# A change to a kernel

A Trainium2 kernel in Tile for eight cores. Each change is traced through the code before it is run; then its result is given, and at the end why.

## The inputs

From the reference program:

~~~python
D_MODEL = 1024
BATCH = 1
SEQ = 2048
DEPTH = 1
CHUNK = 64
N_MIXERS = 4
EXPAND = 2
D_INNER = EXPAND * D_MODEL
EPS = 1e-6
CONV_K = 31
FOX_HEAD_DIM = 128
FOX_HEADS = D_INNER // FOX_HEAD_DIM
QUERY_BLOCK = 128
GLA_HEADS = 4
GLA_KEY_DIM = D_INNER // 2
GLA_DK = GLA_KEY_DIM // GLA_HEADS
GLA_DV = D_INNER // GLA_HEADS
GLA_GATE_RANK = 16
GLA_GATE_NORM = 16.0
LRU_CONV_K = 4
LRU_BLOCKS = 16
LRU_BLOCK_W = D_INNER // LRU_BLOCKS
LRU_C = 8.0
kernel_name = "hybrid_interleaved_conv_fox_gla_rglru"
_drawn_inputs = setup_float32
def setup_float32(seed: int = 0) -> dict:
    key = jax.random.key(0)
    ks = iter(jax.random.split(key, 40))
    f32 = jnp.float32
    def nrm(shape, scale):
        return jax.random.normal(next(ks), shape, f32) * scale
    def gain(shape):
        return 1.0 + nrm(shape, 0.01)
    n0, n1, n2, n3 = _count(0), _count(1), _count(2), _count(3)
    E, D = D_INNER, D_MODEL
    a0 = jax.random.uniform(next(ks), (n3, E), f32, 0.9, 0.999)
    s = a0 ** (1.0 / LRU_C)
    lam = jnp.log(s) - jnp.log1p(-s)
    return {
        "x": nrm((BATCH, SEQ, D), 1.0),
        "norm_g": gain((DEPTH, D)),
        "final_g": gain((D,)),
        "conv_w_in": nrm((n0, D, 3 * E), D ** -0.5),
        "conv_w_dw": nrm((n0, CONV_K, E), CONV_K ** -0.5),
        "conv_b_dw": nrm((n0, E), 0.02),
        "conv_ln_g": gain((n0, E)),
        "conv_ln_b": nrm((n0, E), 0.02),
        "conv_w_out": nrm((n0, E, D), E ** -0.5),
        "fox_w_in": nrm((n1, D, 4 * E + FOX_HEADS), D ** -0.5),
        "fox_b_f": 2.0 + nrm((n1, FOX_HEADS), 0.5),
        "fox_w_out": nrm((n1, E, D), E ** -0.5),
        "gla_w_in": nrm((n2, D, 2 * GLA_KEY_DIM + 2 * E), D ** -0.5),
        "gla_w_g1": nrm((n2, D, GLA_GATE_RANK), D ** -0.5),
        "gla_w_g2": nrm((n2, GLA_GATE_RANK, GLA_KEY_DIM), GLA_GATE_RANK ** -0.5),
        "gla_b_g": nrm((n2, GLA_KEY_DIM), 0.02),
        "gla_gn_g": gain((n2, GLA_DV)),
        "gla_w_out": nrm((n2, E, D), E ** -0.5),
        "lru_w_in": nrm((n3, D, 2 * E), D ** -0.5),
        "lru_w_conv": nrm((n3, LRU_CONV_K, E), LRU_CONV_K ** -0.5),
        "lru_b_conv": nrm((n3, E), 0.02),
        "lru_w_a": nrm((n3, LRU_BLOCKS, LRU_BLOCK_W, LRU_BLOCK_W), LRU_BLOCK_W ** -0.5),
        "lru_b_a": nrm((n3, E), 0.02),
        "lru_w_x": nrm((n3, LRU_BLOCKS, LRU_BLOCK_W, LRU_BLOCK_W), LRU_BLOCK_W ** -0.5),
        "lru_b_x": nrm((n3, E), 0.02),
        "lru_lam": lam,
        "lru_w_out": nrm((n3, E, D), E ** -0.5),
    }
def setup_float32(seed=0):
    import zlib
    import numpy as np
    out = dict(_drawn_inputs(seed))
    spreads = {}
    factors = {'norm_g': 24.663,
     'final_g': 200.0,
     'conv_b_dw': 46.43,
     'conv_ln_g': 200.0,
     'conv_ln_b': 129.333}
    for name, (base, spread) in spreads.items():
        noise = np.random.default_rng([zlib.crc32(name.encode()), seed]).standard_normal(out[name].shape)
        drawn = base * np.exp(spread * noise) if base else spread * noise
        out[name] = __import__('jax').numpy.asarray(drawn.astype(out[name].dtype))
    for name, factor in factors.items():
        out[name] = (out[name] * factor).astype(out[name].dtype)
    return out
def setup_inputs():
    return {k: jnp.asarray(v).astype(jnp.bfloat16) for k, v in setup_float32(0).items()}
~~~

## The kernel

This version passes the check below.

~~~python
import concourse.bass as bass
import concourse.tile as tile
from concourse import mybir
from concourse.libnrt import ArmIdentity, CoreAddress, get_dma_mask_from_physical
from concourse.masks import make_identity
from concourse.replica_groups import logical_to_physical_core_id
F32 = mybir.dt.float32
BF16 = mybir.dt.bfloat16
ALU = mybir.AluOpType
ACT = mybir.ActivationFunctionType
GROUPS = [list(range(8))]
D = 1024
E = 2048
K = 31
EPS = 1e-6
def input_shard_spec():
    all8 = ("core_a", "core_b", "hbm")
    return {
        "conv_w_dw": (None, None, all8),
        "conv_b_dw": (None, all8),
    }
def kernel(tc: tile.TileContext, ins: dict, outs: list) -> None:
    nc = tc.nc
    x, w_in, w_out = ins["x"], ins["conv_w_in"], ins["conv_w_out"]
    w_dw, b_dw = ins["conv_w_dw"], ins["conv_b_dw"]
    out = outs[0]
    pid = nc.sync.partition_id()
    def after(dma, inst, why):
        tc.add_manual_dep(
            dma.ins, inst.ins.name,
            mybir.DependencyInfo(mybir.DependencyClass.Sync, mybir.DependencyReason.DATA), reason=why,
        )
    with (
        tc.tile_pool(name="const", bufs=1) as cp,
        tc.tile_pool(name="work", bufs=2) as wp,
        tc.tile_pool(name="ps_ab", bufs=3, space=bass.MemoryType.PSUM) as ps_ab,
        tc.tile_pool(name="ps_co", bufs=3, space=bass.MemoryType.PSUM) as ps_co,
        tc.tile_pool(name="ps_m", bufs=2, space=bass.MemoryType.PSUM) as ps_m,
    ):
        xo = cp.tile([128, 2, D], BF16, name="xo")
        for h in range(2):
            nc.sync.dma_start(out=xo[:, h, :], in_=x[0, bass.ds(pid * 128 + h * 1024, 128), :])
        gbr = cp.tile([32, 128], BF16, name="gbr")
        gnr = cp.tile([8, 128], BF16, name="gnr")
        nc.scalar.dma_start(out=gnr[:], in_=ins["norm_g"][0].rearrange("(a p) -> a p", p=128))
        w_in_k = w_in[0].rearrange("(k p) n -> p k n", p=128)
        w_out_k = w_out[0].rearrange("(k p) n -> p k n", p=128)
        wg = cp.tile([128, 8, E], BF16, name="wg")
        wab = cp.tile([128, 8, 2, 256], BF16, name="wab", tag="wab")
        wo = cp.tile([128, 16, D], BF16, name="wo")
        def load_wab(g):
            return nc.sync.dma_start(out=wab[:, :, g, :], in_=w_in_k[:, :, bass.ds(pid * 256 + g * E, 256)])
        def load_wg(lo, hi):
            return nc.sync.dma_start(out=wg[:, :, lo:hi], in_=w_in_k[:, :, 2 * E + lo : 2 * E + hi])
        load_wg(0, 256)
        load_wab(1)
        load_wg(256, 512)
        order = tc.manual_schedule(engines={mybir.EngineType.PE, mybir.EngineType.Pool})
        order.__enter__()
        head = tc.manual_schedule(engines={mybir.EngineType.DVE, mybir.EngineType.Activation})
        head.__enter__()
        mhalf = cp.tile([128, 1], F32, name="mhalf")
        nc.vector.memset(mhalf[:], -0.5)
        zw = wp.tile([128, 512], BF16, name="zw", tag="v")
        nc.vector.memset(zw[:], 0.0)
        ident = cp.tile([128, 128], BF16, name="ident")
        make_identity(nc, ident[:])
        tri = wp.tile([128, 128], BF16, name="tri", tag="t1", bufs=4)
        nc.gpsimd.memset(tri[:], 0.5)
        nc.gpsimd.affine_select(
            out=tri[:], in_=tri[:], compare_op=ALU.is_ge, fill=0.0, base=0, pattern=[[1, 128]], channel_multiplier=-1
        )
        onesb = cp.tile([128, 128], BF16, name="onesb")
        nc.vector.memset(onesb[:], 1.0)
        V = cp.tile([128, 64], BF16, name="V")
        nc.vector.memset(V[:], 0.0)
        warm = cp.tile([128, 1], F32, name="warm")
        nc.scalar.activation(warm[:], mhalf[:], ACT.Silu)
        wdw = cp.tile([32, 256], BF16, name="wdw")
        nc.scalar.dma_start(out=wdw[0:K, :], in_=w_dw[0])
        pw = ps_ab.tile([128, 512], F32, name="pw", tag="ab")
        def keep_warm(n):
            for i in range(n):
                nc.tensor.matmul(pw[:], lhsT=zw[:, 0:128], rhs=zw[:], start=True, stop=True)
        keep_warm(9)
        pgb = ps_m.tile([128, 8], BF16, name="pgb", tag="m")
        nc.tensor.transpose(pgb[:], gnr[:], ident[0:8, 0:8])
        gb = cp.tile([128, 40], F32, name="gb")
        keep_warm(9)
        W = cp.tile([128, 2, 64, 128], BF16, name="W")
        def zero_w(eng, i):
            return eng.memset(W[:, i // 4, (i % 4) * 16 : (i % 4) * 16 + 16, :].bitcast(F32), 0.0)
        for i in range(4):
            zero_w(nc.gpsimd, i)
        big = cp.tile([128, 4, 64], BF16, name="bigp")
        idq = ident[:].rearrange("p (c j) -> p c j", c=4)
        nc.vector.tensor_copy(big[:, :, 2:34], idq)
        nc.vector.tensor_copy(big[:, :, 34:64], idq[:, :, 0:30])
        nc.vector.tensor_copy(big[:, :, 0:2], idq[:, :, 30:32])
        pm = cp.tile([128, 32, 4, 32], BF16, name="pm", tag="vT")
        ba = big[:]
        nc.vector.tensor_copy(pm[:], bass.AP(ba.tensor, ba.offset + 1, [ba.ap[0], (1, 32), (64, 4), (1, 32)]))
        for i in range(4, 5):
            zero_w(nc.vector, i)
        def rstd_of(ms, add, tag):
            r = wp.tile([128, 1], F32, name="rs_" + tag, tag="rs_" + tag)
            ms2 = wp.tile([128, 1], F32, name="ms_" + tag, tag="ms_" + tag)
            nc.vector.tensor_scalar(ms2[:], ms, add, None, ALU.add)
            nc.gpsimd.tensor_tensor(out=r[:], in0=ms2[:], in1=mhalf[:], op=ALU.pow)
            return r
        def w_taps(blk):
            pes = []
            for q16 in range(2):
                pe = ps_co.tile([128, 16, 32], F32, name="pe", tag="co")
                pes.append(pe)
                for qq in range(16):
                    q = q16 * 16 + qq
                    nc.tensor.matmul(
                        pe[:, qq, :], lhsT=pm[:, 31 - q].rearrange("p c j -> p (c j)"),
                        rhs=V[:, blk * 32 : blk * 32 + 32], start=True, stop=True,
                    )
            return pes
        def w_fill(blk, pes):
            Em = wp.tile([128, 2, 32, 32], BF16, name="Em", tag="Em", bufs=1)
            for q16 in range(2):
                qs = slice(q16 * 16, q16 * 16 + 16)
                for m in range(2):
                    nc.vector.tensor_tensor(
                        out=Em[:, m, :, qs],
                        in0=pes[q16][:].rearrange("p q j -> p j q"),
                        in1=mask[:, m, qs].unsqueeze(1).to_broadcast([128, 32, 16]),
                        op=ALU.mult,
                    )
            for cg in range(4):
                ps = slice(cg * 32, cg * 32 + 32)
                dst = W[ps, :, blk * 32 : blk * 32 + 32, cg * 32 : cg * 32 + 32]
                if cg < 3:
                    nc.vector.tensor_copy(dst, Em[ps])
                else:
                    nc.scalar.activation(dst, Em[ps], ACT.Copy)
        hno = cp.tile([128, 2, 2, 8, 64], BF16, name="hno")
        hnb = [cp.tile([128, 2, 8, 512], BF16, name=f"hnb{h}", tag=f"hna{h}") for h in range(2)]
        hna = [[hnb[h][:, c] for c in range(2)] for h in range(2)]
        ya = [[cp.tile([128, 8, 128], BF16, name=f"ya{h}{b}") for b in range(2)] for h in range(2)]
        ys = [[cp.tile([128, 8, 128], BF16, name=f"ys{h}{b}", tag=f"ys{h}{b}") for b in range(2)] for h in range(2)]
        early = tc.collective(
            replica_groups=GROUPS,
            shared_outs=[t[:] for t in hnb] + [t[:] for p in ya for t in p],
            sems=8,
        )
        cc = early.__enter__()
        def send(i, dst, src, **pattern):
            inc = cc.remote_dma_broadcast_einops(dst, src, remote_sem=cc.sems[i], **pattern)
            cc.wait_inc(cc.sems[i], inc, acquire=[dst])
        rx = []
        def row_sums(h):
            sq = wp.tile([128, D], BF16, name="sq", tag="sq", bufs=1)
            ss = wp.tile([128, 2], F32, name="ss", tag="ss")
            nc.scalar.activation(
                sq[:, 0:512], xo[:, h, 0:512], ACT.Square, scale=1.0 / 32.0, accum_out=ss[:, 0:1]
            )
            nc.vector.scalar_tensor_tensor(
                sq[:, 512:1024], xo[:, h, 512:1024], 1.0 / D, xo[:, h, 512:1024], ALU.mult, ALU.mult,
                accum_out=ss[:, 1:2],
            )
            nc.vector.tensor_scalar(ss[:, 1:2], ss[:, 1:2], EPS, None, ALU.add)
            return ss
        ss0 = row_sums(0)
        rx.append(rstd_of(ss0[:, 0:1], ss0[:, 1:2], "x"))
        ss1 = row_sums(1)
        nc.scalar.dma_start(out=gbr[0:16, :], in_=ins["conv_ln_g"][0].rearrange("(a p) -> a p", p=128))
        nc.scalar.dma_start(out=gbr[16:32, :], in_=ins["conv_ln_b"][0].rearrange("(a p) -> a p", p=128))
        bbc = cp.tile([128, 256], BF16, name="bbc")
        nc.scalar.dma_start(out=bbc[:], in_=b_dw[0:1, :].to_broadcast([128, 256]))
        pts = []
        sg = cp.tile([128, 2, 2, 8, 128], BF16, name="sg")
        def gate(cb, hs):
            pg = ps_m.tile([128, 2, 128], F32, name="pg", tag="m")
            n = len(hs)
            for k in range(8):
                nc.tensor.matmul(
                    pg[:, 0:n, :], lhsT=wg[:, k, cb * 128 : cb * 128 + 128],
                    rhs=hno[:, hs[0] : hs[0] + n, :, k, :], start=(k == 0), stop=(k == 7),
                )
            nc.scalar.activation(sg[:, hs[0] : hs[0] + n, cb % 2, cb // 2, :], pg[:, 0:n, :], ACT.Silu)
        def scale_rows(h):
            hn = wp.tile([128, D], BF16, name="hn", tag="hn")
            nc.vector.tensor_scalar(hn[:], xo[:, h, :], rx[h][:], None, ALU.mult)
            pt = ps_m.tile([128, 8, 128], BF16, name="pt", tag="m")
            pts.append(pt)
            if h == 0:
                nc.vector.tensor_copy(gb[:, 32:40], pgb[:])
            for k in range(8):
                nc.tensor.transpose(pt[:, k, :], hn[:, k * 128 : (k + 1) * 128], ident[:])
        def share_rows(h):
            for c in range(2):
                cp_hn = nc.vector.tensor_tensor(
                    out=hno[:, h, c], in0=pts[h][:, :, c * 64 : c * 64 + 64],
                    in1=gb[:, 32:40].unsqueeze(2).to_broadcast([128, 8, 64]), op=ALU.mult,
                )
                send(h * 2 + c, hna[h][c], hno[:, h, c].rearrange("p k t -> p (k t)"), repeat="R p f -> S p R f")
                if h == 0 and c == 0:
                    after(load_wab(0), cp_hn, "first gather first")
        scale_rows(0)
        rx.append(rstd_of(ss1[:, 0:1], ss1[:, 1:2], "x"))
        keep_warm(5)
        share_rows(0)
        for cb in range(2):
            gate(cb, [0])
        scale_rows(1)
        mask = cp.tile([128, 2, 32], BF16, name="mask")
        for cg in range(4):
            ps = slice(cg * 32, cg * 32 + 32)
            nc.vector.tensor_copy(
                V[cg * 32 : cg * 32 + K, :].rearrange("k (b j) -> k b j", b=2),
                wdw[0:K, :].rearrange("k (b c j) -> k b c j", b=2, c=4)[:, :, cg, :],
            )
            nc.vector.tensor_copy(mask[ps, 0, :], tri[ps, cg * 32 : cg * 32 + 32])
        nc.vector.tensor_scalar(mask[:, 1, :], mask[:, 0, :], -1.0, 0.5, ALU.mult, ALU.add)
        pes0 = w_taps(0)
        share_rows(1)
        biasT = cp.tile([128, 2, 32], BF16, name="biasT")
        for cg in range(4):
            ps = slice(cg * 32, cg * 32 + 32)
            nc.vector.tensor_copy(biasT[ps], bbc[ps, :].rearrange("k (b c j) -> k b c j", b=2, c=4)[:, :, cg, :])
        identf = cp.tile([128, 128], F32, name="identf")
        nc.vector.tensor_copy(identf[:], ident[:])
        for cb in range(2, 4):
            gate(cb, [0])
        for cb in range(4):
            gate(cb, [1])
        pgb2 = ps_m.tile([128, 32], BF16, name="pgb2", tag="m")
        nc.tensor.transpose(pgb2[:], gbr[:], ident[0:32, 0:32])
        for i in range(5, 8):
            zero_w(nc.vector, i)
        w_fill(0, pes0)
        nc.vector.tensor_copy(gb[:, 0:32], pgb2[:])
        pid_v = nc.vector.partition_id()
        head.__exit__(None, None, None)
        vT = cp.tile([128, 2, 65, 32], BF16, name="vT", tag="vT")
        nc.vector.memset(vT[:, :, 0, :], 0.0)
        tanhs = []
        def ab(h, blk, c):
            hr = hna[h][c].rearrange("p r (k t) -> p k r t", k=8)
            pa = ps_ab.tile([128, 512], F32, name="pa", tag="ab")
            pb = ps_ab.tile([128, 512], F32, name="pb", tag="ab")
            for g, pp in ((1, pb), (0, pa)):
                for k in range(8):
                    nc.tensor.matmul(
                        pp[:], lhsT=wab[:, k, g, blk * 128 : blk * 128 + 128],
                        rhs=hr[:, k], start=(k == 0), stop=(k == 7),
                    )
            th = wp.tile([128, 512], F32, name="th", tag="th")
            tanhs.append(nc.scalar.activation(th[:], pb[:], ACT.Tanh, scale=0.5))
            v = wp.tile([128, 512], BF16, name="v", tag="v")
            nc.vector.scalar_tensor_tensor(v[:], th[:], 1.0, pa[:], ALU.add, ALU.mult)
            dst = vT[:, blk, 1 + h * 32 : 33 + h * 32, :].rearrange("p (r c i) j -> p r c (i j)", r=8, c=2)[:, :, c, :]
            nc.vector.transpose(dst, v[:].rearrange("p (r t) -> p r t", r=8))
        def conv(h, blk):
            yv = wp.tile([128, 32, 32], BF16, name="yv", tag="hn")
            for jh in range(2):
                pc = ps_co.tile([128, 16, 32], F32, name="pc", tag="co")
                for jj in range(16):
                    j = jh * 16 + jj
                    for m in range(2):
                        nc.tensor.matmul(
                            pc[:, jj, :], lhsT=W[:, m, blk * 32 + j, :],
                            rhs=vT[:, blk, h * 32 + 1 - m : h * 32 + 33 - m, j],
                            start=(m == 0), stop=(m == 1),
                        )
                nc.vector.tensor_tensor(
                    out=yv[:, :, jh * 16 : jh * 16 + 16].rearrange("p b j -> p j b"),
                    in0=pc[:],
                    in1=biasT[:, blk, jh * 16 : jh * 16 + 16].unsqueeze(2).to_broadcast([128, 16, 32]),
                    op=ALU.add,
                )
            nc.vector.transpose(ys[h][blk][:].rearrange("p s t -> p (s t)"), yv[:].rearrange("p b j -> p (b j)"))
            send(
                4 + h * 2 + blk, ya[h][blk][:].rearrange("p s t -> p (s t)"), ys[h][blk][:].rearrange("p s t -> p (s t)"),
                rearrange="R p (S f) -> S p (R f)", sizes={"f": 128},
            )
        z = [None, None]
        bc = [None, None]
        stat = [None, None]
        def sums(h):
            y = ya[h]
            pgm = ps_co.tile([128, 128], F32, name="pgm", tag="co")
            psm = ps_co.tile([128, 4], F32, name="psm", tag="co")
            for i in range(16):
                nc.tensor.matmul(
                    psm[:, 0:1], lhsT=y[i // 8][:, i % 8, :], rhs=onesb[:, 0:1], start=(i == 0), stop=(i == 15)
                )
            for i in range(16):
                yc = y[i // 8][:, i % 8, :]
                nc.tensor.matmul(pgm[:], lhsT=yc, rhs=yc, start=(i == 0), stop=(i == 15))
            dg = wp.tile([128, 128], F32, name="dg", tag="dg")
            st = wp.tile([128, 3], F32, name="st", tag="st")
            dm = wp.tile([128, 2, 128], BF16, name="dm", tag="dm")
            nc.vector.tensor_scalar(st[:, 0:1], psm[:, 0:1], 1.0 / E, None, ALU.mult)
            nc.vector.tensor_tensor(out=st[:, 1:2], in0=st[:, 0:1], in1=st[:, 0:1], op=ALU.mult)
            nc.vector.scalar_tensor_tensor(
                dg[:], pgm[:], 1.0 / E, identf[:], ALU.mult, ALU.mult, accum_out=st[:, 2:3]
            )
            ms = wp.tile([128, 1], F32, name="ms_y", tag="ms_y")
            nc.vector.tensor_scalar(ms[:], st[:, 2:3], st[:, 1:2], EPS, ALU.subtract, ALU.add)
            rs = wp.tile([128, 1], F32, name="rs_y", tag="rs_y")
            nc.gpsimd.tensor_tensor(out=rs[:], in0=ms[:], in1=mhalf[:], op=ALU.pow)
            nc.vector.tensor_scalar(dm[:, 0, :], identf[:], st[:, 0:1], None, ALU.mult)
            nc.vector.tensor_scalar(dm[:, 1, :], identf[:], rs[:], None, ALU.mult)
            stat[h] = dm
        def spread(h):
            dm = stat[h]
            pbc = ps_m.tile([128, 2, 128], F32, name="pbc", tag="m")
            b = wp.tile([128, 2, 128], BF16, name="bc", tag="bc")
            nc.tensor.matmul(pbc[:], lhsT=onesb[:], rhs=dm[:], start=True, stop=True)
            nc.vector.tensor_copy(b[:], pbc[:])
            bc[h] = b
        def normalise(h, qs):
            b = bc[h]
            if z[h] is None:
                z[h] = [cp.tile([128, 8, 128], BF16, name=f"z{h}{b}", tag=f"ys{h}{b}") for b in range(2)]
            for q in qs:
                rs = slice(q * 2, q * 2 + 2)
                for blk in range(2):
                    t1 = wp.tile([128, 2, 128], BF16, name="t1", tag="t1", bufs=4)
                    nc.vector.tensor_tensor(
                        out=t1[:], in0=ya[h][blk][:, rs, :], in1=b[:, 0:1, :].to_broadcast([128, 2, 128]),
                        op=ALU.subtract,
                    )
                    nc.vector.tensor_tensor(
                        out=t1[:], in0=t1[:], in1=b[:, 1:2, :].to_broadcast([128, 2, 128]), op=ALU.mult
                    )
                    t2 = wp.tile([128, 2, 128], BF16, name="t2", tag="t2", bufs=4)
                    for i in range(2):
                        cb = (q * 2 + i) * 2 + blk
                        nc.scalar.activation(
                            t2[:, i, :], t1[:, i, :], ACT.Silu, bias=gb[:, 16 + cb : 17 + cb], scale=gb[:, cb : cb + 1]
                        )
                    nc.vector.tensor_tensor(out=z[h][blk][:, rs, :], in0=t2[:], in1=sg[:, h, blk, rs, :], op=ALU.mult)
        po = [[None, None], [None, None]]
        pq = []
        def resid_quarters():
            po[1][0] = ps_co.tile([128, 512], F32, name="po", tag="co")
            nc.tensor.matmul(po[1][0][:], lhsT=ident[:], rhs=xo[:, 1, 0:512], start=True, stop=False)
            for i in range(2):
                pool, tag = ((ps_co, "co"), (ps_ab, "ab"))[i]
                t = pool.tile([128, 256], F32, name=f"pq{i}", tag=tag)
                nc.tensor.matmul(
                    t[:], lhsT=ident[:], rhs=xo[:, 1, 512 + i * 256 : 768 + i * 256], start=True, stop=False
                )
                pq.append(t)
        def proj_quarter(i):
            for cb in range(16):
                nc.tensor.matmul(
                    pq[i][:], lhsT=z[1][cb % 2][:, cb // 2, :], rhs=wo[:, cb, 512 + i * 256 : 768 + i * 256],
                    start=False, stop=(cb == 15),
                )
        def resid(h):
            for dh in range(2):
                pool, tag = (ps_ab, "ab") if h == 0 else (ps_co, "co")
                po[h][dh] = pool.tile([128, 512], F32, name="po", tag=tag)
                nc.tensor.matmul(
                    po[h][dh][:], lhsT=ident[:], rhs=xo[:, h, dh * 512 : dh * 512 + 512], start=True, stop=False
                )
        def proj(h, cbs, dhs):
            for cb in cbs:
                for dh in dhs:
                    nc.tensor.matmul(
                        po[h][dh][:], lhsT=z[h][cb % 2][:, cb // 2, :], rhs=wo[:, cb, dh * 512 : dh * 512 + 512],
                        start=False, stop=(cb == 15),
                    )
        fg = cp.tile([128, D], BF16, name="fg")
        arriving = {}
        for k in range(8):
            place = ArmIdentity(k, n=128)
            home = logical_to_physical_core_id(place.logical - place.logical % 8, 0)
            if place.pa.phys != home:
                arriving[place.logical % 8] = get_dma_mask_from_physical(place.pa.phys, home).bit_count()
        def to_root(dst, src, sem_of, waits, barrier=None):
            for arm in tc.SwitchCoreId([mybir.EngineType.Pool], n=128):
                rank = arm.logical % 8
                home = logical_to_physical_core_id(arm.logical - rank, arm.node_id_4)
                if rank:
                    to = CoreAddress.from_physical(home)
                    late.remote_dma(
                        dst(rank), src, remote_sem=late.sems[sem_of(rank)], pid=to.pnc, routing_id=to.rid,
                        dma_engine_mask=get_dma_mask_from_physical(arm.pa.phys, home),
                    )
                else:
                    if barrier is not None:
                        late.wait_entry_barrier(synchronizes=[barrier])
                    for sem, count, ap in waits:
                        late.wait_inc(late.sems[sem], count, acquire=[ap])
        def square_sum(h, dh, ss):
            sq = wp.tile([128, 512], BF16, name="sq2", tag="sq", bufs=1)
            nc.scalar.activation(sq[:], po[h][dh][:], ACT.Square, scale=1.0 / 32.0, accum_out=ss[:, dh : dh + 1])
        def rows_of(h):
            return out[0, h * 1024 : h * 1024 + 1024, :].rearrange("(r p) f -> p r f", p=128)
        def finish_first():
            of = [wp.tile([128, 512], F32, name=f"of{dh}", tag="th") for dh in range(2)]
            ss = wp.tile([128, 2], F32, name="ss2", tag="ss2")
            ob = wp.tile([128, D], BF16, name="ob", tag="hn")
            for dh in range(2):
                ds = slice(dh * 512, dh * 512 + 512)
                square_sum(0, dh, ss)
                nc.vector.tensor_tensor(out=of[dh][:], in0=po[0][dh][:], in1=fg[:, ds], op=ALU.mult)
                if dh == 0:
                    nc.vector.tensor_scalar(ss[:, 0:1], ss[:, 0:1], EPS, None, ALU.add)
            r = rstd_of(ss[:, 1:2], ss[:, 0:1], "o")
            for dh in range(2):
                nc.vector.tensor_scalar(ob[:, dh * 512 : dh * 512 + 512], of[dh][:], r[:], None, ALU.mult)
            return ob
        def deliver_first(ob):
            dst = og[0]
            to_root(
                lambda rank: dst[:, rank], ob[:], lambda rank: 0,
                [(0, sum(arriving.values()), dst[:])], barrier=dst[:],
            )
            with tc.If(pid == 0):
                nc.sync.dma_start(out=rows_of(0)[:, 0, :], in_=ob[:])
                nc.sync.dma_start(out=rows_of(0)[:, 1:8, :], in_=dst[:, 1:8, :])
        ob1f = cp.tile([128, D // 2 + 1], F32, name="ob1")
        ob1 = ob1f[:].bitcast(BF16)
        ss1o = cp.tile([128, 3], F32, name="ss1o")
        def finish_left():
            sq = wp.tile([128, 512], BF16, name="sq2", tag="sq", bufs=1)
            nc.scalar.activation(sq[:], po[1][0][:], ACT.Square, scale=1.0 / 32.0, accum_out=ss1o[:, 0:1])
            nc.vector.tensor_tensor(out=ob1[:, 0:512], in0=po[1][0][:], in1=fg[:, 0:512], op=ALU.mult)
            nc.vector.tensor_scalar(ss1o[:, 0:1], ss1o[:, 0:1], EPS, None, ALU.add)
            dst = og[1]
            to_root(lambda rank: dst[:, rank, 0:256], ob1f[:, 0:256], lambda rank: rank, [])
        def finish_right():
            of = [wp.tile([128, 256], F32, name=f"ofq{i}", tag="th") for i in range(2)]
            ms = wp.tile([128, 1], F32, name="ms_o", tag="ms_o")
            rcol = ob1f[:, 512:513]
            for i in range(2):
                sq = wp.tile([128, 256], BF16, name="sq2", tag="sq", bufs=1)
                nc.scalar.activation(sq[:], pq[i][:], ACT.Square, scale=1.0 / 32.0, accum_out=ss1o[:, 1 + i : 2 + i])
                if i == 0:
                    nc.vector.tensor_scalar(ss1o[:, 0:1], ss1o[:, 0:1], ss1o[:, 1:2], None, ALU.add)
                    nc.vector.tensor_tensor(
                        out=of[0][:], in0=pq[0][:], in1=fg[:, 512:768], op=ALU.mult
                    )
            nc.vector.tensor_scalar(ms[:], ss1o[:, 2:3], ss1o[:, 0:1], None, ALU.add)
            nc.gpsimd.tensor_tensor(out=rcol, in0=ms[:], in1=mhalf[:], op=ALU.pow)
            nc.vector.tensor_tensor(out=of[1][:], in0=pq[1][:], in1=fg[:, 768:1024], op=ALU.mult)
            nc.scalar.activation(ob1[:, 512:768], of[0][:], ACT.Copy, scale=rcol)
            nc.vector.tensor_scalar(ob1[:, 768:1024], of[1][:], rcol, None, ALU.mult)
            own = wp.tile([128, 512], BF16, name="own", tag="v")
            nc.vector.tensor_scalar(own[:], ob1[:, 0:512], rcol, None, ALU.mult)
            dst = og[1]
            to_root(
                lambda rank: dst[:, rank, 256:513], ob1f[:, 256:513], lambda rank: rank,
                [(rank, 2 * arriving[rank], dst[:, rank]) for rank in range(1, 8)],
            )
            rows = rows_of(1)
            for arm in tc.Switch({mybir.EngineType.SP: pid, mybir.EngineType.DVE: pid_v}, 8):
                if arm == 0:
                    nc.sync.dma_start(out=rows[:, 0, 0:512], in_=own[:])
                    nc.sync.dma_start(out=rows[:, 0, 512:1024], in_=ob1[:, 512:1024])
                    for rank in (1, 2, 4, 5, 6, 7, 3):
                        full = dst[:, rank]
                        half = full.bitcast(BF16)
                        nc.vector.tensor_scalar(half[:, 0:512], half[:, 0:512], full[:, 512:513], None, ALU.mult)
                        nc.sync.dma_start(out=rows[:, rank, :], in_=half[:, 0:D])
        ab(0, 0, 0)
        w_fill(1, w_taps(1))
        for lo, hi in ((512, 1024), (1024, 1536), (1536, 2048)):
            after(load_wg(lo, hi), tanhs[0], "gathers first")
        for c in range(4):
            after(
                nc.sync.dma_start(out=wo[:, c * 4 : (c + 1) * 4, :], in_=w_out_k[:, c * 4 : (c + 1) * 4, :]),
                tanhs[0], "gathers first",
            )
        after(
            nc.sync.dma_start(out=fg[:], in_=ins["final_g"][:].unsqueeze(0).to_broadcast([128, D])),
            tanhs[0], "gathers first",
        )
        ab(0, 1, 0)
        ab(0, 0, 1)
        ab(0, 1, 1)
        conv(0, 0)
        for cb in range(4, 8):
            gate(cb, [0])
        conv(0, 1)
        for cb in range(8, 16):
            gate(cb, [0])
        ab(1, 0, 0)
        sums(0)
        ab(1, 0, 1)
        spread(0)
        normalise(0, [0, 1])
        ab(1, 1, 0)
        conv(1, 0)
        normalise(0, [2, 3])
        ab(1, 1, 1)
        resid(0)
        proj(0, range(0, 4), [0, 1])
        conv(1, 1)
        proj(0, range(4, 16), [0, 1])
        with tc.manual_schedule(engines={mybir.EngineType.DVE, mybir.EngineType.Activation}):
            sums(1)
            ob0 = finish_first()
        for cb in range(4, 8):
            gate(cb, [1])
        spread(1)
        early.__exit__(None, None, None)
        og = [
            cp.tile([128, 8, D], BF16, name="og0", tag="hna0"),
            cp.tile([128, 8, D // 2 + 1], F32, name="og1", tag="hna1"),
        ]
        late_cm = tc.collective(replica_groups=GROUPS, shared_outs=[t[:] for t in og], sems=8)
        late = late_cm.__enter__()
        deliver_first(ob0)
        for cb in range(8, 16):
            gate(cb, [1])
        normalise(1, [0, 1, 2, 3])
        resid_quarters()
        proj(1, range(0, 16), [0])
        proj_quarter(0)
        proj_quarter(1)
        finish_left()
        with tc.manual_schedule(engines={mybir.EngineType.DVE, mybir.EngineType.Activation}):
            finish_right()
        late_cm.__exit__(None, None, None)
        order.__exit__(None, None, None)
~~~

## The check

Each version is built for the chip and then run in the instruction-level simulator with its race detector on. The run must end, and the outputs must be finite and agree with the reference within bounds. A version can fail by a data race, a semaphore race, a deadlock, NaN or inf, wrong values, a read of memory that it has not written, or a refusal by the build. The simulator fills memory that was never written with NaN and refuses most reads of bytes that still belong to an earlier tile. Tile gives a tile its slot at its first write; tiles of one tag take their slots in the order in which the code first writes them, while other ready work may be reordered; a deadlock over slots is found when the kernel is built. The race detector takes semaphore waits and drains, with what follows from them, as order. Queue order serves between TensorE's matmuls and transposes, except in the row-tile case below; on another engine it does not order a compute instruction's write after an earlier compute instruction's read, whatever the distance. It also counts as data races, when nothing orders them, two engines on one PSUM bank and 32-partition quadrant, reads included; two matmuls from different row tiles of one tiling mode into one bank and quadrant; and two Pool instructions in which different Q7 cores both read or both write the same 16 partitions, the cores being counted from each operand's start partition. A wait on an engine's compute instruction covers its earlier compute instructions. Most reads of SBUF or PSUM bytes last written under another tensor's name are refused, padding included.

## Change 1, to the kernel above

~~~diff
--- before.py
+++ after.py
@@ -65,7 +65,7 @@
         nc.vector.memset(zw[:], 0.0)
         ident = cp.tile([128, 128], BF16, name="ident")
         make_identity(nc, ident[:])
-        tri = wp.tile([128, 128], BF16, name="tri", tag="t1", bufs=4)
+        tri = cp.tile([128, 128], BF16, name="tri")
         nc.gpsimd.memset(tri[:], 0.5)
         nc.gpsimd.affine_select(
             out=tri[:], in_=tri[:], compare_op=ALU.is_ge, fill=0.0, base=0, pattern=[[1, 128]], channel_multiplier=-1
@@ -235,7 +235,6 @@
             zero_w(nc.vector, i)
         w_fill(0, pes0)
         nc.vector.tensor_copy(gb[:, 0:32], pgb2[:])
-        pid_v = nc.vector.partition_id()
         head.__exit__(None, None, None)
         vT = cp.tile([128, 2, 65, 32], BF16, name="vT", tag="vT")
         nc.vector.memset(vT[:, :, 0, :], 0.0)
@@ -282,7 +281,8 @@
         z = [None, None]
         bc = [None, None]
         stat = [None, None]
-        def sums(h):
+        CBS = [(half * 4 + i) * 2 + blk for half in range(2) for blk in range(2) for i in range(4)]
+        def sums(h, before=None, between=None):
             y = ya[h]
             pgm = ps_co.tile([128, 128], F32, name="pgm", tag="co")
             psm = ps_co.tile([128, 4], F32, name="psm", tag="co")
@@ -293,9 +293,11 @@
             for i in range(16):
                 yc = y[i // 8][:, i % 8, :]
                 nc.tensor.matmul(pgm[:], lhsT=yc, rhs=yc, start=(i == 0), stop=(i == 15))
-            dg = wp.tile([128, 128], F32, name="dg", tag="dg")
+            dg = wp.tile([128, 128], F32, name="dg", tag="dg", bufs=1)
+            if before is not None:
+                before()
             st = wp.tile([128, 3], F32, name="st", tag="st")
-            dm = wp.tile([128, 2, 128], BF16, name="dm", tag="dm")
+            dm = wp.tile([128, 2, 128], BF16, name="dm", tag="dm", bufs=1)
             nc.vector.tensor_scalar(st[:, 0:1], psm[:, 0:1], 1.0 / E, None, ALU.mult)
             nc.vector.tensor_tensor(out=st[:, 1:2], in0=st[:, 0:1], in1=st[:, 0:1], op=ALU.mult)
             nc.vector.scalar_tensor_tensor(
@@ -306,6 +308,8 @@
             rs = wp.tile([128, 1], F32, name="rs_y", tag="rs_y")
             nc.gpsimd.tensor_tensor(out=rs[:], in0=ms[:], in1=mhalf[:], op=ALU.pow)
             nc.vector.tensor_scalar(dm[:, 0, :], identf[:], st[:, 0:1], None, ALU.mult)
+            if between is not None:
+                between()
             nc.vector.tensor_scalar(dm[:, 1, :], identf[:], rs[:], None, ALU.mult)
             stat[h] = dm
         def spread(h):
@@ -315,28 +319,34 @@
             nc.tensor.matmul(pbc[:], lhsT=onesb[:], rhs=dm[:], start=True, stop=True)
             nc.vector.tensor_copy(b[:], pbc[:])
             bc[h] = b
-        def normalise(h, qs):
-            b = bc[h]
+        t1s = {}
+        def centre(h, ch, on_dve):
             if z[h] is None:
                 z[h] = [cp.tile([128, 8, 128], BF16, name=f"z{h}{b}", tag=f"ys{h}{b}") for b in range(2)]
-            for q in qs:
-                rs = slice(q * 2, q * 2 + 2)
-                for blk in range(2):
-                    t1 = wp.tile([128, 2, 128], BF16, name="t1", tag="t1", bufs=4)
-                    nc.vector.tensor_tensor(
-                        out=t1[:], in0=ya[h][blk][:, rs, :], in1=b[:, 0:1, :].to_broadcast([128, 2, 128]),
-                        op=ALU.subtract,
-                    )
-                    nc.vector.tensor_tensor(
-                        out=t1[:], in0=t1[:], in1=b[:, 1:2, :].to_broadcast([128, 2, 128]), op=ALU.mult
-                    )
-                    t2 = wp.tile([128, 2, 128], BF16, name="t2", tag="t2", bufs=4)
-                    for i in range(2):
-                        cb = (q * 2 + i) * 2 + blk
-                        nc.scalar.activation(
-                            t2[:, i, :], t1[:, i, :], ACT.Silu, bias=gb[:, 16 + cb : 17 + cb], scale=gb[:, cb : cb + 1]
-                        )
-                    nc.vector.tensor_tensor(out=z[h][blk][:, rs, :], in0=t2[:], in1=sg[:, h, blk, rs, :], op=ALU.mult)
+            blk, rs = ch % 2, slice((ch // 2) * 4, (ch // 2) * 4 + 4)
+            t1 = wp.tile([128, 4, 128], BF16, name="t1", tag="t1", bufs=3)
+            nc.vector.tensor_tensor(
+                out=t1[:], in0=ya[h][blk][:, rs, :], in1=bc[h][:, 0:1, :].to_broadcast([128, 4, 128]), op=ALU.subtract
+            )
+            nc.vector.tensor_tensor(
+                out=t1[:], in0=t1[:], in1=bc[h][:, 1:2, :].to_broadcast([128, 4, 128]), op=ALU.mult
+            )
+            t2 = wp.tile([128, 4, 128], BF16, name="t2", tag="t2", bufs=2)
+            for i in range(4):
+                cb = ((ch // 2) * 4 + i) * 2 + blk
+                gain, shift = gb[:, cb : cb + 1], gb[:, 16 + cb : 17 + cb]
+                if on_dve:
+                    nc.vector.tensor_scalar(t1[:, i, :], t1[:, i, :], gain, shift, ALU.mult, ALU.add)
+                else:
+                    nc.scalar.activation(t2[:, i, :], t1[:, i, :], ACT.Silu, bias=shift, scale=gain)
+            if on_dve:
+                nc.scalar.activation(t2[:], t1[:], ACT.Silu)
+            t1s[h, ch] = t2
+        def gated(h, ch):
+            blk, rs = ch % 2, slice((ch // 2) * 4, (ch // 2) * 4 + 4)
+            nc.vector.tensor_tensor(
+                out=z[h][blk][:, rs, :], in0=t1s[h, ch][:], in1=sg[:, h, blk, rs, :], op=ALU.mult
+            )
         po = [[None, None], [None, None]]
         pq = []
         def resid_quarters():
@@ -350,10 +360,10 @@
                 )
                 pq.append(t)
         def proj_quarter(i):
-            for cb in range(16):
+            for cb in CBS:
                 nc.tensor.matmul(
                     pq[i][:], lhsT=z[1][cb % 2][:, cb // 2, :], rhs=wo[:, cb, 512 + i * 256 : 768 + i * 256],
-                    start=False, stop=(cb == 15),
+                    start=False, stop=(cb == CBS[15]),
                 )
         def resid(h):
             for dh in range(2):
@@ -367,7 +377,7 @@
                 for dh in dhs:
                     nc.tensor.matmul(
                         po[h][dh][:], lhsT=z[h][cb % 2][:, cb // 2, :], rhs=wo[:, cb, dh * 512 : dh * 512 + 512],
-                        start=False, stop=(cb == 15),
+                        start=False, stop=(cb == CBS[15]),
                     )
         fg = cp.tile([128, D], BF16, name="fg")
         arriving = {}
@@ -396,19 +406,26 @@
             nc.scalar.activation(sq[:], po[h][dh][:], ACT.Square, scale=1.0 / 32.0, accum_out=ss[:, dh : dh + 1])
         def rows_of(h):
             return out[0, h * 1024 : h * 1024 + 1024, :].rearrange("(r p) f -> p r f", p=128)
-        def finish_first():
-            of = [wp.tile([128, 512], F32, name=f"of{dh}", tag="th") for dh in range(2)]
-            ss = wp.tile([128, 2], F32, name="ss2", tag="ss2")
+        first = {}
+        def first_half(dh):
+            if dh == 0:
+                first["of"] = [wp.tile([128, 512], F32, name=f"of{i}", tag="th") for i in range(2)]
+                first["ss"] = wp.tile([128, 2], F32, name="ss2", tag="ss2")
+            of, ss = first["of"], first["ss"]
+            square_sum(0, dh, ss)
+            nc.vector.tensor_tensor(
+                out=of[dh][:], in0=po[0][dh][:], in1=fg[:, dh * 512 : dh * 512 + 512], op=ALU.mult
+            )
+            if dh == 0:
+                nc.vector.tensor_scalar(ss[:, 0:1], ss[:, 0:1], EPS, None, ALU.add)
+            else:
+                first["r"] = rstd_of(ss[:, 1:2], ss[:, 0:1], "o")
+        def first_scale():
             ob = wp.tile([128, D], BF16, name="ob", tag="hn")
             for dh in range(2):
-                ds = slice(dh * 512, dh * 512 + 512)
-                square_sum(0, dh, ss)
-                nc.vector.tensor_tensor(out=of[dh][:], in0=po[0][dh][:], in1=fg[:, ds], op=ALU.mult)
-                if dh == 0:
-                    nc.vector.tensor_scalar(ss[:, 0:1], ss[:, 0:1], EPS, None, ALU.add)
-            r = rstd_of(ss[:, 1:2], ss[:, 0:1], "o")
-            for dh in range(2):
-                nc.vector.tensor_scalar(ob[:, dh * 512 : dh * 512 + 512], of[dh][:], r[:], None, ALU.mult)
+                nc.vector.tensor_scalar(
+                    ob[:, dh * 512 : dh * 512 + 512], first["of"][dh][:], first["r"][:], None, ALU.mult
+                )
             return ob
         def deliver_first(ob):
             dst = og[0]
@@ -454,15 +471,16 @@
                 [(rank, 2 * arriving[rank], dst[:, rank]) for rank in range(1, 8)],
             )
             rows = rows_of(1)
-            for arm in tc.Switch({mybir.EngineType.SP: pid, mybir.EngineType.DVE: pid_v}, 8):
-                if arm == 0:
-                    nc.sync.dma_start(out=rows[:, 0, 0:512], in_=own[:])
-                    nc.sync.dma_start(out=rows[:, 0, 512:1024], in_=ob1[:, 512:1024])
-                    for rank in (1, 2, 4, 5, 6, 7, 3):
-                        full = dst[:, rank]
-                        half = full.bitcast(BF16)
-                        nc.vector.tensor_scalar(half[:, 0:512], half[:, 0:512], full[:, 512:513], None, ALU.mult)
-                        nc.sync.dma_start(out=rows[:, rank, :], in_=half[:, 0:D])
+            turns = (1, 2, 4, 5, 6, 7, 3)
+            for rank in turns:
+                full = dst[:, rank]
+                half = full.bitcast(BF16)
+                nc.vector.tensor_scalar(half[:, 0:512], half[:, 0:512], full[:, 512:513], None, ALU.mult)
+            with tc.If(pid == 0):
+                nc.sync.dma_start(out=rows[:, 0, 0:512], in_=own[:])
+                nc.sync.dma_start(out=rows[:, 0, 512:1024], in_=ob1[:, 512:1024])
+                for rank in turns:
+                    nc.sync.dma_start(out=rows[:, rank, :], in_=dst[:, rank].bitcast(BF16)[:, 0:D])
         ab(0, 0, 0)
         w_fill(1, w_taps(1))
         for lo, hi in ((512, 1024), (1024, 1536), (1536, 2048)):
@@ -489,34 +507,48 @@
         sums(0)
         ab(1, 0, 1)
         spread(0)
-        normalise(0, [0, 1])
+        for ch in range(2):
+            centre(0, ch, False)
+            gated(0, ch)
         ab(1, 1, 0)
         conv(1, 0)
-        normalise(0, [2, 3])
+        for ch in range(2, 4):
+            centre(0, ch, False)
+            gated(0, ch)
         ab(1, 1, 1)
         resid(0)
-        proj(0, range(0, 4), [0, 1])
+        proj(0, CBS[0:4], [0, 1])
         conv(1, 1)
-        proj(0, range(4, 16), [0, 1])
-        with tc.manual_schedule(engines={mybir.EngineType.DVE, mybir.EngineType.Activation}):
-            sums(1)
-            ob0 = finish_first()
-        for cb in range(4, 8):
+        proj(0, CBS[4:16], [0, 1])
+        dve = tc.manual_schedule(engines={mybir.EngineType.DVE})
+        dve.__enter__()
+        sums(1, before=lambda: first_half(0), between=lambda: first_half(1))
+        for cb in (4, 6, 5, 7):
             gate(cb, [1])
         spread(1)
+        centre(1, 0, True)
+        ob0 = first_scale()
         early.__exit__(None, None, None)
         og = [
             cp.tile([128, 8, D], BF16, name="og0", tag="hna0"),
             cp.tile([128, 8, D // 2 + 1], F32, name="og1", tag="hna1"),
         ]
+        nc.vector.memset(og[1][:, :, D // 2 : D // 2 + 1], 1.0)
         late_cm = tc.collective(replica_groups=GROUPS, shared_outs=[t[:] for t in og], sems=8)
         late = late_cm.__enter__()
         deliver_first(ob0)
-        for cb in range(8, 16):
+        centre(1, 1, False)
+        for cb in CBS[8:16]:
             gate(cb, [1])
-        normalise(1, [0, 1, 2, 3])
+        gated(1, 0)
+        centre(1, 2, True)
+        gated(1, 1)
+        centre(1, 3, True)
+        gated(1, 2)
+        gated(1, 3)
+        dve.__exit__(None, None, None)
         resid_quarters()
-        proj(1, range(0, 16), [0])
+        proj(1, CBS, [0])
         proj_quarter(0)
         proj_quarter(1)
         finish_left()
~~~

### Trace

1. The hunks in order.
- `tri` moves from `wp` tag `t1` to its own slot in `cp` (256 B).
- `pid_v` goes; it served only the `Switch` in `finish_right`.
- `CBS` is new. `sums` takes `before` and `between`; `dg` and `dm` go to `bufs=1`.
- `normalise` becomes `centre` and `gated`, with `[128, 4, 128]` tiles, `t1` at 3 slots, `t2` at 2, and an `on_dve` path.
- `proj` and `proj_quarter` walk `CBS` and stop at `CBS[15]`.
- `finish_first` splits into `first_half` and `first_scale`.
- `finish_right`: seven DVE multiplies on `og[1]` leave the arm for rank 0; only the stores stay under `tc.If(pid == 0)`.
- The main sequence is reordered under a DVE manual schedule, and a `memset` writes column 512 of `og[1]`.

2. Space. `t1` goes from 4×512 to 3×1024 (+1024), `t2` from 4×512 to 2×1024 (0), `dg` 1024 to 512 (-512), `dm` 1024 to 512 (-512), `tri` +256. The net is +256 B. In `cp`: `wg` 32768, `wo` 32768, `W` 32768, `wab` 8192, `xo` 4096, `hno` 4096, `hnb0` 16384, tag `hna1` 16416, `ya` 8192, `ys` 8192, `sg` 8192, `vT` 8320, `fg` 2048, `ob1` about 2080, and the small tiles with `tri` about 3968, so about 188480. In `wp`: `v` 2048, `t1` 3072, `t2` 2048, `Em` 4096, `sq` 2048, `hn` 4096, `th` 4096, `bc` 1024, `dg` 512, `dm` 512, and columns 576, so 24128. The total is 212608 against 208 KiB = 212992, which the Trainium skill's SBUF page gives as approximately what is usable. It fits by 384 B.

3. `CBS` by hand: half 0, blk 0 gives 0, 2, 4, 6; blk 1 gives 1, 3, 5, 7; half 1 gives 8, 10, 12, 14, then 9, 11, 13, 15. All 16 occur once and `CBS[15]` is 15. `proj(0, CBS[0:4], ...)` needs `z[0][0]` rows 0 to 3, written by `gated(0, 0)`. The accumulation starts in `resid` with `start=True`. Closed.

4. `centre` and `gated`: chunk 3 has blk 1 and rows 4:8; `cb = (4 + i) * 2 + 1` gives 9, 11, 13, 15, matching `sg[:, h, blk, rs, :]`. On DVE, `gain` and `shift` are both F32 `[128, 1]` columns, so the two pointer scalars share a dtype. The DVE path gives `t1*gain + shift`, then `Silu` with no bias, the same function. Closed as to values.

5. Can the slots jam under the fixed DVE order? The order is centre(1,0), first_scale, memset, centre(1,1), gated(1,0), centre(1,2), gated(1,1), centre(1,3), gated(1,2), gated(1,3).
- `t2` has two slots. Chunk 2 needs the slot of chunk 0, which `gated(1, 0)` frees before `centre(1, 2)`. Chunk 3 needs that of chunk 1, freed by `gated(1, 1)`, also earlier.
- `t1` has three. Chunk 3 reuses chunk 0's after its ACT `Silu`, which waits on nothing later.
- `gated(1, 0)` and `gated(1, 1)` need `sg` for cb 0 to 7, all gated earlier. `gated(1, 2)` and `gated(1, 3)` need cb 8 to 15, which PE issues before `resid_quarters()` and ACT drains without DVE.
No cycle.

6. `sums(1)` with the lambdas: `before()` is traced after `proj(0)`, a tracked dependence, so `po[0][0]` is complete when `first_half(0)` reads it. `of` takes two `th` slots, freed by `first_scale`; `finish_right` writes the next `th` tiles later. `between()` issues `rstd_of(..., "o")` on Pool after the `rs_y` pow, and neither waits on the other. `dm` at one slot is rewritten in `sums(1)` after `spread(0)` has read it, earlier on PE. The ACT order is now free, and the one-slot `sq` is written in code order. Closed.

7. `tri` in `cp`: written by Pool, read into `mask` by DVE, a tracked dependence. Closed.

8. The memset: `nc.vector.memset(og[1][:, :, D // 2 : D // 2 + 1], 1.0)` is the first write of `og1` on tag `hna1`. It waits for the last readers of `hnb1`, the `ab(1, ...)` matmuls. It precedes the `late` collective, which lists `og[1]` among its `shared_outs`. Whether the entry signal to peers covers it rests on the builder's collective; the printed lines place the write before that entry and show no conflict.

9. The moved multiplies: `nc.vector.tensor_scalar(half[:, 0:512], half[:, 0:512], full[:, 512:513], ...)` for ranks 1, 2, 4, 5, 6, 7, 3 now stand outside any `pid` test, so all eight cores run them. Who wrote `og[1][:, rank, 0:256]` on each core?
- Core 0: the peers' `late.remote_dma(dst(rank), ...)` lands there, and Pool's arm for rank 0 runs `wait_inc` with `acquire=[dst[:, rank]]`. Written under `og1`.
- Cores 1 to 7: `pid=to.pnc` names the group's home core as the only destination. Nothing lands in their own `og[1]`, and their Pool arm takes the `if rank:` branch with no `wait_inc`.

10. What do bytes `half[:, 0:512]` hold on core 3, say? The stride per rank is 513 × 4 = 2052 B. Rank 1's half covers bytes 2052 to 3076. The memset wrote only bytes 2048 to 2052 (rank 0's column), 4100 to 4104 (rank 1's), and so on to 16412 to 16416. The half was last written by the gather into `hnb1`, 2 × 8 × 512 × 2 = 16384 B in the same slot. For rank 7 the half is 14364 to 15388, also inside `hnb1`.
So the scalar is initialised on every core, but the 1024-byte vector operand is not. Its old contents are finite activations, but they belong to `hnb1`, and the check refuses most reads of bytes last written under another tensor's name. That the product is discarded on those cores does not alter the read.

11. Could something transfer ownership of the whole tile? The memset covers one column in 513. `shared_outs` declares a destination, and no printed line writes its contents on cores 1 to 7. Before the change, `if arm == 0:` kept these reads on core 0. The finding stands unless the collective's entry marks the whole tile as written.

12. The remaining place: the stores under `tc.If(pid == 0)` read `dst[:, rank].bitcast(BF16)[:, 0:D]` after the DVE multiply. On core 0 columns 512:1024 came from the second transfer. Correct there.

13. Weighing: slots, accumulation order and space close, the last by 384 B. The one fault is the read on the seven cores that are not the root, of `og1` halves still holding `hnb1`. It is met on every schedule, at the first multiply for rank 1. The forecast is a refused read of another tile's data, with doubt only over how the collective treats its shared outputs.

Verdict before the run: it reads memory that it has not written, or goes out of bounds (chance of passing: 23 in 100).

### Result

The version read memory that it had not written, or went out of bounds.

~~~text
concourse.bass_interp.WorkerFailure: Worker process crashed during simulation: 5 (exit code 1)
Worker 5 raised RuntimeError: Attempt to read data for sbuf tensor og1_1299 (id: 111) accessed memory that's potentially conflicting with
- hnb1_183 (line 142, id: 26)
~~~

## Trying a fix

Steps 9 and 10 found this fault: worker 5, not the root, reads og1_1299 in the first unconditional multiply, where the bytes still belong to hnb1_183. The repair must write bytes 0 to 1024 of ranks 1 to 7 under og1 before late begins, keeping the multiplies unconditional.

~~~diff
--- before.py
+++ after.py
@@ -535,4 +535,5 @@
         ]
         nc.vector.memset(og[1][:, :, D // 2 : D // 2 + 1], 1.0)
+        nc.vector.memset(og[1][:, 1:8, 0 : D // 4], 0.0)
         late_cm = tc.collective(replica_groups=GROUPS, shared_outs=[t[:] for t in og], sems=8)
         late = late_cm.__enter__()
~~~

The 256 fp32 words per rank are exactly the 512 BF16 elements of `half[:, 0:512]`, so every operand of the seven multiplies is now written under og1 and finite. Space stays at 212608 B. The new write stands beside the column memset, before the collective's entry, so it needs the same ordering against arrivals on core 0. The main risk is a race there, or a fault on core 0 that the crash hid. Chance of passing: 77 in 100.

The patched version passed the check.

The run confirms that every core may now run the seven multiplies: each operand is written under `og1` first, and no race with the arrivals on core 0 was reported. The patch gives the bytes an owner and so removes the refused read. On the seven cores that are not the root the seven products are still discarded and the stored rows are the same, so it only quiets the check; the patched version was not run on a chip. It gives up only a DVE write of 1792 words per partition on every core. The unconditional multiplies stay, and no other printed place needs mending.

## Why change 1 failed

The rule is the check's: most reads of bytes last written under another tensor's name are refused, even where the product is discarded. Before the change `if arm == 0:` protected these lines, since `to_root` fills `og[1]` on the group's home core alone.

On a chip the seven cores would multiply stale bytes in place, and only `tc.If(pid == 0)` stores rows. Core 0's halves come from the peers. The code therefore shows an objection of the checker only; not run on a chip.

The trace in hindsight. The forecast was right, and steps 9 and 10 decided it. Step 6 holds: `finish_right` writes `ofq0` and `ofq1` under tag `th` after `first_scale`, and `between()` issues its pow after the `rs_y` pow. Step 9's "runs `wait_inc`" is loose: the call only declares the count, and core 0's later reads of `dst[:, rank]` are what wait for it. Step 8 left the entry signal open; the patched version, with both memsets in front of the `late` collective, ran without a reported race. Step 11 asked whether the collective's entry marks the whole tile as written, and the refused read settles that it does not. Step 2's 384 B margin stands on an approximate limit and an unitemised 3968 B of small tiles; the build got past it.

To carry over. When a compute instruction is moved out of a branch taken by one core, check for every other core who wrote each byte of its operands under that tile's name, especially where the tile reuses another's slot.
